# A change to a kernel

A Trainium2 kernel in Tile. Each change is traced through the code before it is run; then its result is given, and at the end why.

## The inputs

From the reference program:

~~~python
D_MODEL = 1024
BATCH = 1
SEQ = 512
DEPTH = 1
HEAD_DIM = 64
BLOCK = 128
EPS = 1e-6
NEG_INF = -1e30
SWA_Q_HEADS = 8
SWA_KV_HEADS = 2
SWA_WINDOW = 128
DIL_PATTERNS = ((128, 1), (512, 4), (2048, 16))
N_DIL = 3
DIL_HEADS = 4
SSM_GROUP = 16
SSM_GROUPS = 32
SSM_WIDTH = SSM_GROUP * SSM_GROUPS
SSM_STATE = 64
DT_MIN = 1e-3
DT_MAX = 1e-1
N_BRANCH = 3
FFN_DIM = 2816
CONV_WIDTH = 3
A_Q = SWA_Q_HEADS * HEAD_DIM
A_KV = SWA_KV_HEADS * HEAD_DIM
B_Q = N_DIL * DIL_HEADS * HEAD_DIM
B_KV = DIL_HEADS * HEAD_DIM
GATE_W = N_BRANCH * D_MODEL
IN_SPLITS = (A_Q, A_KV, A_KV, B_Q, B_KV, B_KV, SSM_WIDTH, GATE_W)
IN_WIDTH = A_Q + 2 * A_KV + B_Q + 2 * B_KV + SSM_WIDTH + GATE_W
kernel_name = "hybrid_swa_dilated_s5_gated_block"
~~~

The reference program's inputs, by name, type and shape:

~~~text
x: float32 [1, 512, 1024]
norm_mix: float32 [1, 1024]
w_in: float32 [1, 1024, 5632]
attn_sinks: float32 [1, 8]
ssm_lambda_re: float32 [1, 32, 64]
ssm_lambda_im: float32 [1, 32, 64]
ssm_log_dt: float32 [1, 32]
ssm_b_re: float32 [1, 32, 64, 16]
ssm_b_im: float32 [1, 32, 64, 16]
ssm_c_re: float32 [1, 32, 16, 64]
ssm_c_im: float32 [1, 32, 16, 64]
ssm_d: float32 [1, 512]
w_glu: float32 [1, 512, 512]
b_glu: float32 [1, 512]
w_branch_a: float32 [1, 512, 1024]
w_branch_b: float32 [1, 256, 1024]
w_branch_c: float32 [1, 512, 1024]
w_out: float32 [1, 1024, 1024]
norm_ffn: float32 [1, 1024]
w_up: float32 [1, 1024, 5632]
conv_w: float32 [1, 3, 5632]
conv_b: float32 [1, 5632]
w_down: float32 [1, 2816, 1024]
norm_final: float32 [1024]
~~~

## The kernel

This version passes the check below. Parts that the changes do not touch are left out, as marked.

~~~python
import math
from contextlib import ExitStack
import concourse.bass as bass
import concourse.tile as tile
from concourse import mybir
from concourse._compat import with_exitstack
from concourse.masks import make_identity
F32 = mybir.dt.float32
F32R = mybir.dt.float32r
I32 = mybir.dt.int32
AF = mybir.ActivationFunctionType
ALU = mybir.AluOpType
AX = mybir.AxisListType
NWARM = 32
AUX_FIRST = (7, 11, 15, 19, 33, 35)
T = 512
DM = 1024
KD = DM // 128
NT = T // 128
FF = 2816
NF = FF // 128
EPS = 1e-6
NEG = -1e30
SCALE = 0.125
C_QA, C_KA, C_VA, C_QD, C_KD, C_VD, C_U, C_G = 0, 512, 640, 768, 1536, 1792, 2048, 2560
# ... lines 26 to 32 left out
):
    nc = tc.nc
    V, S, G, PE, SY = nc.vector, nc.scalar, nc.gpsimd, nc.tensor, nc.sync
    ctx.enter_context(tc.manual_schedule())
    const = ctx.enter_context(tc.tile_pool(name="const", bufs=1))
    st = ctx.enter_context(tc.tile_pool(name="st", bufs=4))
    hp_ = ctx.enter_context(tc.tile_pool(name="hT", bufs=1))
    yp = ctx.enter_context(tc.tile_pool(name="y8k", bufs=3))
    sl = ctx.enter_context(tc.tile_pool(name="sl", bufs=46))
    dr = ctx.enter_context(tc.tile_pool(name="dr", bufs=2, space=bass.MemoryType.DRAM))
    psp = ctx.enter_context(tc.tile_pool(name="psp", bufs=2, space=bass.MemoryType.PSUM))
    PSB = {"mm": 2, "sc": 2, "pt": 2, "o": 2}
    def slot(shape, dt=F32, name="s"):
        return sl.tile(shape, dt, tag="s", name=name)
    def y8(shape, dt=F32, name="y"):
        return yp.tile(shape, dt, tag="y8", name=name)
    def bank(tag, shape=(128, 512), name=None):
        return psp.tile(list(shape), F32, tag=tag, bufs=PSB[tag], name=name or tag)
    def cst(shape, name, dt=F32):
        return const.tile(shape, dt, name=name)
    def copy_act(o, i, scale=None):
        if scale is None:
            S.activation(o, i, AF.Copy)
        else:
            S.activation(o, i, AF.Copy, scale=scale)
    class Chunk:
        def __init__(self, loads, pieces):
            self.loads, self.defs, self.p = loads, pieces, {}
            self.own = pieces[0][2] is not None
        def load(self):
            self.raw = st.tile([128, 2048], F32, tag="raw", bufs=2, name="raw")
            for dst, src in self.loads:
                SY.dma_start(dst(self.raw), src)
        def split(self, i, hi_eng=None, lo_eng=None):
            shape, pairs, mk = self.defs[i]
            hi, lo = (mk or piece)(shape, "whi"), (mk or piece)(shape, "wlo")
            for view, src in pairs:
                r = src(self.raw)
                if hi_eng is None:
                    copy_act(view(hi), r)
                else:
                    hi_eng.tensor_copy(view(hi), r)
                (lo_eng or V).tensor_tensor(view(lo), r, view(hi).bitcast(F32), op=ALU.subtract)
            self.p[i] = (hi, lo)
    def piece(shape, tag):
        return st.tile(shape, F32R, tag=tag, name=tag)
    def full(t):
        return t
    def cols(w, c0, nl=1):
        def v(r):
            return r[:, :].rearrange("p (k n) -> p k n", n=256)
        wv = w.rearrange("(k p) n -> p k n", p=128)
        n = KD // nl
        c = Chunk([(lambda r, i=i: v(r)[:, i * n:i * n + n, :], wv[:, i * n:i * n + n, c0:c0 + 256])
                   for i in range(nl)],
                  [([128, 4, 256], [(lambda t: t[:, :, :], lambda r, i=i: v(r)[:, 4 * i:4 * i + 4, :])], None)
                   for i in range(2)])
        c.get = lambda k, a: tuple(t[:, k % 4, a * 128:a * 128 + 128] for t in c.p[k // 4])
        return c
    def qcols(w, cc):
        def v(r):
            return r[:, :].rearrange("p (k g n) -> p k g n", g=2, n=128)
        def src(r, i, j):
            return v(r)[:, 4 * i:4 * i + 4].rearrange("p k g (j d) -> p k j g d", j=2)[:, :, j, :, :]
# ... lines 97 to 106 left out
    def rows(nk, n, loads):
        pc = 1024 // nk
        def v(r):
            return r[:, :].rearrange("p (k n) -> p k n", n=n)
        c = Chunk([(lambda r, d=d: d(v(r)), s) for d, s in loads],
                  [([128, nk, pc], [(lambda t: t[:, :, :], lambda r, i=i: v(r)[:, :, i * pc:(i + 1) * pc])], None)
                   for i in range(n // pc)])
        def get(k, a):
            o = a * 128 % pc
            return tuple(t[:, k, o:o + 128] for t in c.p[a * 128 // pc])
        c.get = get
        return c
    def krows(w, k0, nk, c0, mk=None):
        def v(r):
            return r[:, 0:nk * 512].rearrange("p (k n) -> p k n", n=512)
        c = Chunk([(v, w.rearrange("(k p) n -> p k n", p=128)[:, k0:k0 + nk, c0:c0 + 512])],
                  [([128, 2, 512], [(lambda t: t[:, :, :], lambda r, i=i: v(r)[:, 2 * i:2 * i + 2, :])], None)
                   for i in range(nk // 2)] if mk is None else
                  [([128, 1, 512], [(lambda t: t[:, :, :], lambda r, i=i: v(r)[:, i:i + 1, :])], mk)
                   for i in range(nk)])
        n = 2 if mk is None else 1
        c.get = lambda k: tuple(t[:, k % n, :] for t in c.p[k // n])
        return c
    class Sum:
        def __init__(self, k0, nk, col, row):
            self.k0, self.nk, self.col, self.row = k0, nk, col, row
            self.src = w_down[0].rearrange("(k h p) n -> p k h n", h=2, p=128)
            self.defs, self.p, self.own, self.plus = [1], {}, False, None
            self.raw, self.next, self.summed = None, None, False
        def block(self, col, row):
            return self.src[:, self.k0:self.k0 + self.nk, row, col * 512:col * 512 + 512]
        def load(self):
            self.raw = raw_tile(self.nk)
            SY.dma_start(self.raw, self.block(self.col, self.row))
            if self.acc:
                G.dma_start(self.raw, self.block(*self.acc), accum_op=ADD)
        def sum(self):
            if self.plus is not None and not self.acc and not self.summed:
                V.tensor_tensor(self.raw, self.raw, self.plus.raw, op=ADD)
            self.summed = True
        def split(self, i, hi_eng=None, lo_eng=None):
            r = self.raw
            self.sum()
            hi, lo = (piece([128, 2, 512], n)[:, 0:self.nk, :] for n in ("whi", "wlo"))
            copy_act(hi, r)
            if self.next is not None and self.next.raw is not None:
                self.next.sum()
            V.tensor_tensor(lo, r, hi.bitcast(F32), op=SUB)
            self.p[0] = (hi, lo)
        def get(self, k):
            return tuple(t[:, k, :] for t in self.p[0])
    def mm3(ps, w, xh, xl, first, last):
        wh, wl = w
        PE.matmul(ps, wh, xh, start=first, stop=False)
        PE.matmul(ps, wh, xl, start=False, stop=False)
        PE.matmul(ps, wl, xh, start=False, stop=last)
    def mm3m(ps, xh, xl, w, first, last):
        wh, wl = w
        PE.matmul(ps, xh, wh, start=first, stop=False)
        PE.matmul(ps, xh, wl, start=False, stop=False)
        PE.matmul(ps, xl, wh, start=False, stop=last)
    def tile_mm(ps, w, c, nk, act, o=slice(0, T)):
        for k in range(nk):
            xh, xl = act(k)
            mm3(ps[:, o], w.get(k, c), xh[:, o], xl[:, o], k == 0, k == nk - 1)
# ... lines 172 to 175 left out
    def add(chunk, fn):
        units.append((chunk, fn))
        return len(units) - 1
    def before(u, *fns):
        plan.setdefault(u, []).extend(fns)
# ... lines 181 to 190 left out
        def load_to(n):
            while state["loaded"] < min(n, len(order)):
                if isinstance(order[state["loaded"]], Sum) and rn[0] >= 4 and not RB:
                    return
                order[state["loaded"]].load()
                state["loaded"] += 1
# ... lines 197 to 234 left out
    def emit(fn):
        if deferring[0]:
            queue.append(fn)
        else:
            fn()
    def pump(n):
        for _ in range(min(n, len(queue))):
            queue.pop(0)()
    def ts(o, i, s1, op0, s2=None, op1=None):
        if op1 is None:
            emit(lambda: V.tensor_scalar(o, i, s1, None, op0=op0))
        else:
            emit(lambda: V.tensor_scalar(o, i, s1, s2, op0=op0, op1=op1))
        return o
    def stt(o, a, s, b, op0, op1):
        emit(lambda: V.scalar_tensor_tensor(o, a, s, b, op0=op0, op1=op1))
        return o
    def tt(o, a, b, op, eng=None):
        emit(lambda: (eng or V).tensor_tensor(o, a, b, op=op))
        return o
# ... lines 255 to 262 left out
    def load_x(t):
        SY.dma_start(xa[t // 2][:, t % 2, :], x[0, t * 128:(t + 1) * 128, :])
# ... lines 265 to 293 left out
    hT = [hp_.tile([128, KD, T], F32R, tag=n, name=n) for n in ("hTh", "hTl")]
    stat = cst([128, 32], "stat")
    def rstd_of(dst, ss):
        V.tensor_scalar(dst, ss, 1.0 / DM, EPS, op0=ALU.mult, op1=ALU.add)
        G.tensor_tensor(dst, dst, mhalf.to_broadcast(list(dst.shape)), op=ALU.pow)
# ... lines 299 to 315 left out
    def square1(t):
        junk = st.tile([128, DM], F32, tag="whi", name="junk")
        S.activation(junk, xa[t // 2][:, t % 2, :], AF.Square, accum_out=stat[:, t:t + 1])
    def rstd1(t):
        rstd_of(stat[:, 4 + t:5 + t], stat[:, t:t + 1])
    def scale1(t):
        xv, rs = xa[t // 2][:, t % 2, :], stat[:, 4 + t:5 + t]
        if t % 2 == 0:
            V.tensor_scalar(xv, xv, rs, None, op0=ALU.mult)
        else:
            copy_act(xv[:, 512:], xv[:, 512:], scale=rs)
            V.tensor_scalar(xv[:, :512], xv[:, :512], rs, None, op0=ALU.mult)
    def trans1(pair, hook=lambda: None):
        to_hT(pair, [lambda k, i=i: xa[pair][:, i, k * 128:(k + 1) * 128] for i in range(2)], vcol[:, 0:8], hT,
              ("pt", "sc", "pt", "sc"), hook)
    def h_act(k):
        return hT[0][:, k, :], hT[1][:, k, :]
# ... lines 333 to 335 left out
    def u_first(c):
        for a in range(2):
            ups[c, a] = bank("mm" if c == 0 else "o")
        kh = KD // 2
        for kind, ks in ((0, range(KD)), (2, range(kh)), (1, range(KD)), (2, range(kh, KD))):
            for a in range(2):
                for k in ks:
                    w, xa_ = cu[c].get(k, a)[kind // 2], h_act(k)[kind % 2]
                    PE.matmul(ups[c, a][:, P0_], w, xa_[:, P0_], start=kind == 0 and k == 0,
                              stop=kind == 2 and k == KD - 1)
    def u_second(c):
        if c == 0:
            uT[0] = y8([128, 4, T], name="uT")
        for a in range(2):
            tile_mm(ups[c, a], cu[c], a, KD, h_act, P1_)
            copy_act(uT[0][:, 2 * c + a, :], ups[c, a])
# ... lines 352 to 357 left out
    def masks_pool():
        G.memset(maskA, 0.0)
        G.memset(maskB, 0.0)
        for m_, strict in ((maskA, 1), (maskB, 0)):
            G.affine_select(out=m_[:, 128:256], in_=m_[:, 128:256], pattern=[[-1, 128]], base=0,
                            channel_multiplier=1, compare_op=ALU.is_ge, fill=NEG)
            G.affine_select(out=m_[:, 0:128], in_=m_[:, 0:128], pattern=[[1, 128]], base=-strict,
                            channel_multiplier=-1, compare_op=ALU.is_ge, fill=NEG)
    def masks_dve():
        V.tensor_reduce(mod4, ident[:, :].rearrange("p (a b) -> p b a", b=4), axis=AX.X, op=ALU.add)
        V.tensor_scalar(mod4, mod4, -1.0, -NEG, op0=ALU.add, op1=ALU.mult)
        V.tensor_tensor(mask2[:, :].rearrange("p (a b) -> p a b", b=4),
                        maskB[:, 128:256].rearrange("p (a b) -> p a b", b=4),
                        mod4[:, None, :].to_broadcast([128, 32, 4]), op=ALU.min)
        V.tensor_scalar(nsink, sink, -1.0, None, op0=ALU.mult)
        V.tensor_reduce(i32, ident[:, :].rearrange("p (b c) -> p c b", c=32), axis=AX.X, op=ALU.add)
    cnt = [0]
    def tiny(n=16, dt=F32):
        cnt[0] += 1
        return cst([128, n], f"t{cnt[0]}", dt)[:, :]
    MUL, ADD, SUB = ALU.mult, ALU.add, ALU.subtract
    MAGIC = 12582912.0
    ex = [tiny() for _ in range(4)]
    exi = tiny(dt=I32)
    def exact_exp(o, i):
        c, k, r, p = ex
        ts(c, i, -87.0, ALU.max, 88.0, ALU.min)
        ts(k, c, 1.0 / math.log(2.0), MUL, MAGIC, ADD)
        ts(k, k, MAGIC, SUB)
        stt(r, k, -0.693359375, c, MUL, ADD)
        stt(r, k, 2.12194440e-4, r, MUL, ADD)
        ts(p, r, 1.0 / 5040.0, MUL)
        for f in (720.0, 120.0, 24.0, 6.0, 2.0, 1.0):
            stt(p, p, 1.0 / f, r, ADD, MUL)
        ts(exi, k, 127.0, ADD, 8388608.0, MUL)
        return stt(o, p, 1.0, exi.bitcast(F32), ADD, MUL)
    def exact_sincos(sn, cs, th):
        k, r, r2, s = ex
        ts(k, th, 2.0 / math.pi, MUL, MAGIC, ADD)
        ts(k, k, MAGIC, SUB)
        stt(r, k, -1.5703125, th, MUL, ADD)
        stt(r, k, -4.837512969970703125e-4, r, MUL, ADD)
# ... lines 400 to 411 left out
        ts(f, f, MAGIC, ADD)
        ts(f, f, MAGIC, SUB)
        q = stt(tiny(), f, -4.0, k, MUL, ADD)
        e1, e2, e3 = (ts(tiny(), q, float(v), ALU.is_equal) for v in (1, 2, 3))
# ... lines 416 to 427 left out
    def cmul(o, a, b, t, eng=None):
        tt(t[0], a[0], b[0], MUL, eng)
        tt(t[1], a[1], b[1], MUL, eng)
        tt(t[2], a[0], b[1], MUL, eng)
        tt(t[3], a[1], b[0], MUL, eng)
        tt(o[0], t[0], t[1], SUB, eng)
        tt(o[1], t[2], t[3], ADD, eng)
    pcol = cst([128, 48], "pcol")
# ... lines 436 to 440 left out
    def bc(v):
        return v[:, :, None].to_broadcast([128, 16, 16])
    def ssm_cols():
        pp = bank("o")
        PE.transpose(pp[:, 0:48], prow, ident[0:48, 0:48])
        V.tensor_copy(pcol, pp[:, 0:48])
    def ssm_cols2():
        pp = bank("sc")
        PE.transpose(pp[:, 0:48], vrow2, ident[0:48, 0:48])
        V.tensor_copy(vcol2, pp[:, 0:48])
        V.tensor_scalar(bglu_h, vcol2[:, 8:12], 0.5, None, op0=ALU.mult)
    def ssm_scalars():
# ... lines 453 to 468 left out
        tmp2 = tt(tiny(), nr, li, MUL)
        tt(fi, fi, tmp2, SUB)
        tt(fi, fi, den, MUL)
        tt(mag4, mag, mag, MUL)
        tt(mag4, mag4, mag4, MUL)
        deferring[0] = False
    def ssm_phase():
        ct, sq = tiny(), tiny(32)
        def csq(a):
            o = tiny(32)
            tt(sq, a, a, MUL, G)
            tt(ct, a[:, 0:16], a[:, 16:32], MUL, G)
            tt(o[:, 0:16], sq[:, 0:16], sq[:, 16:32], SUB, G)
            tt(o[:, 16:32], ct, ct, ADD, G)
            return o
# ... lines 484 to 500 left out
    def ssm_b():
        deferring[0] = True
        W.append(y8([128, 2, 4, 16, 16], name="W"))
        wt.extend(slot([128, 2, 16, 16], name="wt") for _ in range(2))
        cmul([W[0][:, i, 3] for i in range(2)], [b[:, :, :] for b in braw], [bc(fr), bc(fi)],
             [t[:, i] for t in wt for i in range(2)])
        for tau in (2, 1, 0):
            cmul([W[0][:, i, tau] for i in range(2)], [W[0][:, i, tau + 1] for i in range(2)], [bc(ar), bc(ai)],
                 [t[:, i] for t in wt for i in range(2)])
        deferring[0] = False
    def ssm_c():
        v0 = slot([128, 2, 16, 16], name="V0")
        for i in range(2):
            pb = bank("pt")
            for a in range(4):
                PE.transpose(pb[:, a * 128:(a + 1) * 128], craw[i][:, a].rearrange("r d p -> r (d p)"), ident)
            pbv = pb[:, :].rearrange("p (q g h) -> p q g h", g=2, h=16)
            for g in range(2):
                copy_act(v0[64 * g:64 * g + 64, i], pbv[64 * g:64 * g + 64, :, g, :])
        V0.extend(v0[:, i] for i in range(2))
        DI.append(slot([128, 16, 32], name="DI"))
        tt(DI[0], i32[:, None, :].to_broadcast([128, 16, 32]), dcol[:, :, None].to_broadcast([128, 16, 32]), MUL)
        for i in range(2):
            for g in range(2):
                p = slice(64 * g, 64 * g + 64)
                copy_act(V0b[i][p, :, g, :], V0[i][p], scale=None if i == 0 else -1.0)
    def ssm_cpow():
        Vw.append(y8([128, 2, 4, 16, 16], name="Vw"))
        vt = [slot([128, 2, 16, 16], name="vt") for _ in range(2)]
        prev = V0
        for k in range(4):
            nxt = [Vw[0][:, i, k] for i in range(2)]
            cmul(nxt, prev, [bc(ar), bc(ai)], [t[:, i] for t in vt for i in range(2)], G)
            prev = nxt
            if k in (2, 3):
                yield
    INJ, OB, TZ, US, BDs = {}, {}, {}, {}, []
    def expand(dst, src, j, scale=None):
        for g in range(2):
            p = slice(64 * g, 64 * g + 64)
            copy_act(dst[p, :, :, g, :], src[p].rearrange("p k (t j) h -> p t k j h", j=4)[:, :, :, j, :], scale=scale)
    def ssm_bd(j):
        for i in range(2):
            expand(BDs[j % 2][i], W[0][:, i], j)
        US[j] = slot([128, 4, 128], name="us")
        for tau in range(4):
            V.tensor_copy(US[j][32 * tau:32 * tau + 32],
                          uT[0][32 * j:32 * j + 32].rearrange("p t (c a) -> p t c a", a=4)[:, :, :, tau])
    def ssm_inj(j):
        bd = BDs[j % 2]
        INJ[j] = [slot([128, 4, 128], name="inj") for _ in range(2)]
        for i in range(2):
            pb = bank("pt")
            for t in range(4):
                PE.transpose(pb[:, t * 128:(t + 1) * 128],
                             bd[i][:, t].rearrange("p k g h -> p (k g h)"), ident)
            copy_act(INJ[j][i][:, :, :], pb[:, :].rearrange("p (t c) -> p t c", t=4))
        pk = bank("o", (128, 4, 32))
        for t in range(4):
            for i in range(2):
                PE.matmul(pk[:, t, :], bd[i][:, t].rearrange("p k g h -> p (k g h)"),
                          V0b[i][:, 4 * t + j].rearrange("p g h -> p (g h)"), start=(i == 0), stop=(i == 1))
        tz = TZ[j]
        for ti in range(4):
            for to in range(ti + 1, 4):
                b = 3 - (to - ti)
                copy_act(tz[32 * ti:32 * ti + 32, :, to, :], pk[32 * b:32 * b + 32, :, :])
        for ti in range(4):
            tt(tz[32 * ti:32 * ti + 32, :, ti, :], pk[96:128, :, :],
               DI[0][96:128].rearrange("p (t j) c -> p t j c", j=4)[:, :, j, :], ADD)
    def ssm_ob(j):
        for i in range(2):
            expand(OB[j][i], Vw[0][:, i], j, None if i == 0 else -1.0)
    yS = []
    Es, Xs, A4s = {}, {}, {}
    def ssm_e(j):
        def v(tab):
            return tab.rearrange("p (t j) b -> p t j b", j=4)[:, :, j, :]
        b = [v(t)[:, :, None, :].to_broadcast([128, 4, 8, 16]) for t in eb]
        a = [v(t)[:, :, :, None].to_broadcast([128, 4, 8, 16]) for t in ea]
        E = [slot([128, 4, 8, 16], name="E") for _ in range(2)]
        t0 = slot([128, 4, 8, 16], name="et")
        tt(E[0], b[0], a[0], MUL, G)
        tt(t0, b[1], a[1], MUL, G)
        tt(E[0], E[0], t0, SUB, G)
        tt(E[1], b[0], a[1], MUL, G)
        tt(t0, b[1], a[0], MUL, G)
        tt(E[1], E[1], t0, ADD, G)
        Es[j] = [e[:, :, :, :].rearrange("p t a b -> p (t a b)") for e in E]
        A4s[j] = slot([128, 4, 128], name="a4")
        V.tensor_copy(A4s[j], mag4.rearrange("p (t j) -> p t j", j=4)[:, :, j:j + 1].to_broadcast([128, 4, 128]))
        V.memset(A4s[j][:, :, 0:1], 0.0)
    def ssm_m1(j):
# ... lines 594 to 606 left out
        tt(zr, zr, a, ADD, G)
        tt(zi, zi, b, SUB, G)
        a4 = A4s.pop(j)[:, :, :].rearrange("p t c -> p (t c)")
        V.tensor_tensor_scan(a, a4, zr, 0.0, op0=MUL, op1=ADD)
        V.tensor_tensor_scan(b, a4, zi, 0.0, op0=MUL, op1=ADD)
        yield
        X = [slot([128, 4, 128], name="X") for _ in range(2)]
        x3 = slot([128, 512], name="xt")[:, :]
        def sh(v):
            return v.rearrange("p (t c) -> p t c", c=128)[:, :, 0:127]
# ... lines 617 to 619 left out
        tt(x3, b, Ei, MUL)
        tt(X[0][:, :, 1:128], sh(zr), sh(x3), SUB, G)
        tt(zi, a, Ei, MUL)
        tt(b, b, Er, MUL)
# ... lines 624 to 626 left out
    def ssm_m2(j):
        if not yS:
            yS.append(y8([128, 4, T], name="yS"))
        X, tz, us, ob = Xs.pop(j), TZ.pop(j), US.pop(j), OB.pop(j)
        py = bank("o", (128, 4, 128))
        for t in range(4):
            PE.matmul(py[:, t, :], tz[:, t].rearrange("p a b -> p (a b)"), us[:, t, :], start=True, stop=False)
            for i in range(2):
                PE.matmul(py[:, t, :], ob[i][:, t].rearrange("p k g h -> p (k g h)"), X[i][:, t, :],
                          start=False, stop=(i == 1))
        for tau in range(4):
            o = yS[0][32 * j:32 * j + 32].rearrange("p t (c a) -> p t c a", a=4)[:, :, :, tau]
            copy_act(o, py[32 * tau:32 * tau + 32])
    def to_nat(src, name, strided=False):
        pb = bank("pt")
        v = src[:, :].rearrange("p (i r) -> p r i", r=4) if strided else src[:, :].rearrange("p (b i) -> p b i", b=4)
        for b in range(4):
            PE.transpose(pb[:, b * 128:(b + 1) * 128], v[:, b, :], ident)
        o = slot([128, 4, 128], name=name)
        copy_act(o, pb[:, :].rearrange("p (b c) -> p b c", b=4))
        return o
    proj = {}
    def proj_unit(chunk, a, key):
        def fn():
            ps = bank("mm")
            tile_mm(ps, chunk, a, KD, h_act)
            proj[key] = slot([128, T], name="pj")
            copy_act(proj[key], ps)
        return add(chunk, fn)
    ya = []
    VA = []
    def attn_a(i):
        nk = 1 if i == 0 else 2
        k0 = 0 if i == 0 else (i - 1) * 128
        mx, nm, l, es = (cst([128, 8], f"{n}{i}") for n in ("mxA", "nmA", "lA", "esA"))
        kA = proj["kA"]
        P = {}
        for jp in range(2):
            pb = [bank("sc", (128, 2, 256)) for _ in range(2)]
            for a in range(2):
                for g in range(2):
                    p = slice(64 * g, 64 * g + 64)
                    PE.matmul(pb[g][:, a, 0:nk * 128], proj["qA", 2 * jp + a][p, i * 128:i * 128 + 128],
                              kA[p, k0:k0 + nk * 128], start=True, stop=True)
            for g in range(2):
# ... lines 672 to 693 left out
        for kb in range(nk):
# ... lines 695 to 703 left out
            for g in range(2):
                PE.matmul(po[64 * g:64 * g + 64, :], VA[0][:, k0 // 128 + kb, 64 * g:64 * g + 64], pTs[g],
                          start=(kb == 0), stop=(kb == nk - 1), skip_group_check=True)
        pov = po[:, :].rearrange("p (j q) -> p j q", j=4)
        o = slice(i * 128, i * 128 + 128)
        copy_act(ya[0][:, :, o], pov)
        tt(ya[1][:, :, o], pov, ya[0][:, :, o].bitcast(F32), SUB)
        yield
    zh, zl, yc = {}, {}, []
    GC = math.sqrt(2.0 / math.pi)
    def gelu(t):
# ... lines 715 to 723 left out
        copy_act(zh[t], y)
        tt(zl[t], y, zh[t][:, :].bitcast(F32), SUB)
        yield
    def glu_unit(chunk, t):
        def fn():
            if not yc:
                yc.extend(y8([128, 4, T], F32R, name=f"yc{i}") for i in range(2))
            ps = bank("mm")
            tile_mm(ps, chunk, t, 4, lambda k: (zh[k], zl[k]))
            a = slot([128, T], name="gl")
            S.activation(a, ps, AF.Tanh, bias=bglu_h[:, t:t + 1], scale=0.25)
            stt(a, a, 1.0, yS[0][:, t, :], ADD, MUL)
            copy_act(yc[0][:, t, :], a, scale=0.25)
            stt(yc[1][:, t, :], a, 0.25, yc[0][:, t, :].bitcast(F32), MUL, SUB)
        return add(chunk, fn)
    yb = {}
    VB = {}
    def r4(v):
        return v.rearrange("p (i r) -> p r i", r=4)
    def attn_b(hp):
        mx, nm, l = (cst([128, 3, 4, 2], f"{n}{hp}") for n in ("mxB", "nmB", "lB"))
        kB = proj["kB", hp]
        P0 = {}
        for ip in range(2):
            pb = [bank("sc", (128, 2, 256)) for _ in range(2)]
            for a in range(2):
                i = 2 * ip + a
                nk, k0 = (1, 0) if i == 0 else (2, (i - 1) * 128)
                for e in range(2):
                    p = slice(64 * e, 64 * e + 64)
                    PE.matmul(pb[e][:, a, 0:nk * 128], proj["qB", 0, hp][p, i * 128:i * 128 + 128],
                              kB[p, k0:k0 + nk * 128], start=True, stop=True)
            for e in range(2):
# ... lines 757 to 775 left out
        d1 = dr.tile([T, 4], F32, tag="d1", name="d1")
        nlp = cst([128, 4, 2, 2], f"nlpB{hp}")
        SQ = G
# ... lines 779 to 784 left out
        for g in (1, 2):
            mk = maskB[:, 128:256] if g == 1 else mask2[:, :]
            pb = [bank("sc", (128, 4, 128)) for _ in range(2)]
            for r in range(4):
                for e in range(2):
                    p = slice(64 * e, 64 * e + 64)
                    PE.matmul(pb[e][:, r, :], r4(proj["qB", g, hp][p, :])[:, r, :], r4(kB[p, :])[:, r, :],
                              start=True, stop=True)
            for e in range(2):
# ... lines 794 to 812 left out
        ew = cst([128, 3, 8], f"ewB{hp}")
        tt(ew, mn[:, None, :].to_broadcast([128, 3, 8]), nf, SUB)
        S.activation(ew, ew, AF.Exp)
        tt(lf, lf, ew, MUL)
# ... lines 817 to 820 left out
        d2 = dr.tile([T, 2], F32, tag="d2", name="d2")
# ... lines 822 to 872 left out
        copy_act(yb[hp][0], po)
        tt(yb[hp][1], po, yb[hp][0][:, :].bitcast(F32), SUB)
        yield
    m, th = {}, {}
    def gate_unit(chunk, a, b, d):
        def fn():
            ps = bank("mm")
            tile_mm(ps, chunk, a, KD, h_act)
            t = slot([128, T], name="th")
            S.activation(t, ps, AF.Tanh, scale=0.5)
            if b == 0:
                m[d] = t
            else:
                th[b, d] = t
        return add(chunk, fn)
    def gate_chunks(b):
        return [cols(w_in[0], C_G + b * DM + c * 256) for c in range(4)]
# ... lines 890 to 906 left out
    def mix(d):
        mh[d], ml[d] = slot([128, T], F32R, name="mh"), slot([128, T], F32R, name="ml")
        copy_act(mh[d], m[d], scale=0.5)
        stt(ml[d], m[d], 0.5, mh[d][:, :].bitcast(F32), MUL, SUB)
    def branch_units(nk, loads, act, b):
        n = 2048 // nk
        us_ = []
        for c in range(DM // n):
            ch = rows(nk, n, loads(c * n, n))
            for a in range(n // 128):
                us_.append(branch_unit(ch, a, nk, act, b, c * (n // 128) + a))
        return us_
# ... lines 919 to 923 left out
    def h2_act(k):
        return h2[0][:, k, :], h2[1][:, k, :]
    def residual(t, half, ps, sq):
        o = slice(half * 512, half * 512 + 512)
        v = x1[t // 2][:, t % 2, o]
        tt(v, v, ps, ADD)
        S.activation(ps, v, AF.Square, accum_out=sq[:, half * 4 + t:half * 4 + t + 1])
    def rms(t, sq):
        r = sq[:, 8 + t:9 + t]
        tt(r, sq[:, t:t + 1], sq[:, 4 + t:5 + t], ADD)
        rstd_of(r, r)
        return r
    def out_unit(chunk, pair, half, ci, last):
        def fn():
            if not x1:
                x1.extend(y8([128, 2, DM], name=f"x1{i}") for i in range(2))
                for t in range(NT):
                    SY.dma_start(x1[t // 2][:, t % 2, :], x[0, t * 128:(t + 1) * 128, :])
            toks = (2 * pair, 2 * pair + 1)
            first = ci == (0 if half == 0 else 0)
            order = [(t, k) for k in range(4) for t in toks]
            if first:
                for t in toks:
                    acc[t] = bank(("sc", "o") [half] if pair == 0 else ("sc", "mm")[half], name="acc")
            if ci == 1:
                order = [(t, k) for t in toks for k in range(4)]
            for t, k in order:
                kk = ci * 4 + k
                o = slice(t * 128, t * 128 + 128)
                mm3m(acc[t], mh[kk][:, o], ml[kk][:, o], chunk.get(k), kk == 0, kk == KD - 1)
                if kk == KD - 1:
                    residual(t, half, acc[t], ssq)
                    if last:
                        r = rms(t, ssq)
                        xs[t] = [slot([128, 512], name="xs") for _ in range(2)]
                        for hf in range(2):
                            ts(xs[t][hf], x1[t // 2][:, t % 2, hf * 512:hf * 512 + 512], r, MUL)
        return fn
    def norm2(pair, tags):
        if not h2:
            h2.extend(hp_.tile([128, KD, T], F32R, tag=n, name=n + "2") for n in ("hTh", "hTl"))
        to_hT(pair, [lambda k, x_=xs[2 * pair + i]: x_[k // 4][:, k % 4 * 128:k % 4 * 128 + 128] for i in range(2)],
              vcol2[:, 0:8], h2, tags)
    cpar = cst([128, 4, NF * 2], "cpar")
    cws = []
    def conv_load():
        for i in range(2):
            cws.append(slot([88, 128], name="cw"))
            for a in range(2):
                k = 2 * i + a
                src = conv_w[0, k] if k < 3 else conv_b[0]
                SY.dma_start(cws[i][44 * a:44 * a + 44, :], src.rearrange("(k p) -> k p", p=128))
    def conv_params():
        for i in range(2):
            pb = bank("pt")
            PE.transpose(pb[:, 0:88], cws[i], ident[0:88, 0:88])
            V.tensor_copy(cpar[:, 2 * i:2 * i + 2, :].rearrange("p a k -> p (a k)"), pb[:, 0:88])
    def conv(dst, ps, f):
        S.activation(dst, ps, AF.Identity, bias=cpar[:, 3, f:f + 1], scale=cpar[:, 2, f:f + 1])
        stt(dst[:, 1:T], ps[:, 0:T - 1], cpar[:, 1, f:f + 1], dst[:, 1:T], MUL, ADD)
        stt(dst[:, 2:T], ps[:, 0:T - 2], cpar[:, 0, f:f + 1], dst[:, 2:T], MUL, ADD)
# ... lines 985 to 997 left out
        def product():
            tt(v, v, g, MUL)
            if a and c < NP - 1:
                later.append(lambda: sums(c))
        later.append(product)
    NP, FULL = NF // 2, 5
    H, R = {}, {}
    Q0, Q1 = slice(0, 256), slice(256, 512)
    other = {}
    def store(dt=F32R):
        if other.get(dt):
            return other[dt].pop(0)
        return slot([128, T], dt, name="op")[:, :]
    def parts(key, src, view=lambda t: t):
        h, l = store(), store()
        copy_act(view(h), src)
        tt(view(l), src, view(h).bitcast(F32), SUB)
        H[key] = (h, l)
    def sums(c):
# ... lines 1017 to 1024 left out
        s5 = s6 = a21
        tt(R[c - c % 2, 4][:, Q1 if c % 2 else Q0], a11, a21, SUB)
        tt(s5, a21, a22, SUB)
        parts((c, 1), v[:, 0, :])
        tt(s6, s5, a11, SUB)
        two = lambda t: t.rearrange("p (j n) -> p j n", j=2)
        if c < FULL:
# ... lines 1032 to 1038 left out
    def late(c, i):
        o = Q0 if (c, i) == (NP - 1, 4) else slice(0, T)
        parts((c, i), R.pop((c, i))[:, o], lambda t: t[:, o])
    TOK = {"p1": (1, 0), "p5": (1, 1), "p6": (2, 0), "p4": (2, 1), "p2": (3, 0), "p3": (3, 1)}
    def tok(c, kind):
        if kind == "p7":
            key, j = (c - c % 2, 4), c % 2
        else:
            i, j = TOK[kind]
            key = (c, i)
        return tuple(t[:, j * 256:j * 256 + 256] for t in H[key])
    def up_unit(chunk, c, a, val, o, tag):
        def fn():
            if o.start == 0:
                fps[c, a, val] = bank(tag, name="up")
            tile_mm(fps[c, a, val], chunk, a, KD, h2_act, o)
            if o.stop == T:
                up_use(c, a, val)
        return fn
    gfin, x2, RB, RW, rn = [], [], [], [], [0]
    xd = dr.tile([T, DM], F32, tag="xd", bufs=1, name="xd")
    def park():
        for t in range(NT):
            SY.dma_start(xd[t * 128:(t + 1) * 128, :], x1[t // 2][:, t % 2, :])
    def down_begin():
        x2.append(hp_.tile([128, NT, DM], F32, tag="hTh", name="x2"))
        big = hp_.tile([128, 4, DM], F32, tag="hTl", name="big")
        RB.extend(big[:, j, :] for j in range(4))
    def load_x2(t):
        SY.dma_start(x2[0][:, t, :], xd[t * 128:(t + 1) * 128, :])
    def load_gfin():
        gfin.append(y8([128, 2 * DM], name="gfin")[:, 0:DM])
        SY.dma_start(gfin[0], norm_final[None, :].to_broadcast([128, DM]))
    def raw_tile(nk):
        j = rn[0] % 8
        rn[0] += 1
        if j < 4 and len(RW) <= j // 2:
            RW.append(st.tile([128, 2048], F32, tag="raw", bufs=2, name="raw"))
        t = RW[j // 2][:, j % 2 * 1024:j % 2 * 1024 + 1024] if j < 4 else RB[j - 4]
        return t.rearrange("p (k n) -> p k n", n=512)[:, 0:nk, :]
    PS = {}
    BANK = {"p1": "sc", "p5": "pt", "p6": "mm", "p4": "o", "p2": "sc", "p7": "mm", "p3": "o"}
    def xv(t, half):
        return x2[0][:, t, half * 512:half * 512 + 512]
    def add_to(t, half, ps, op=ADD):
        tt(xv(t, half), xv(t, half), ps, op)
    def square(t, half, junk):
        S.activation(junk, xv(t, half), AF.Square, accum_out=fss[:, 2 * t + half:2 * t + half + 1])
    def down_unit(blocks, kind, first, last, ts_=(0, 1)):
        def fn():
            for t in ts_:
                if first:
                    PS[kind, t] = bank(BANK[kind], name=kind)
                todo = [(ch, k0, k) for ch, k0, n in blocks for k in range(n)]
                for i, (ch, k0, k) in enumerate(todo):
                    xh, xl = (v[:, t * 128:t * 128 + 128] for v in tok(k0 + k, kind))
                    mm3m(PS[kind, t], xh, xl, ch.get(k), first and i == 0, last and i == len(todo) - 1)
                if last:
                    ends(kind, t)
        return fn
    def ends(kind, t):
        ps = PS[kind, t]
        if kind == "p1":
            es[t] = slot([128, 512], name="e")
            copy_act(es[t], ps)
            add_to(t, 0, ps)
        elif kind == "p6":
            tt(es[t], es[t], ps, ADD)
            add_to(2 + t, 0, es[t])
        elif kind == "p4":
            e, p5 = es[t], PS["p5", t]
            add_to(2 + t, 0, ps)
            slow.extend((lambda: tt(e, p5, e, SUB), lambda: add_to(t, 1, e), lambda: add_to(2 + t, 1, e)))
        elif kind == "p2":
            add_to(t, 0, ps)
            square(t, 0, ps)
        elif kind == "p3":
            if t == 1:
                part(0, 1)
                power(0)
            add_to(t, 1, ps)
            square(t, 1, ps)
            ys[t] = slot([128, 512], name="y")
            tt(ys[t], xv(t, 1), gfin[0][:, 512:], MUL)
            if t == 1:
                given(0)
                part(1, 1)
                power(1)
                given(1)
    ys = {}
    def given(t):
        ms = fss[:, 8 + t:9 + t]
        ts(ys[t], ys[t], ms, MUL)
        SY.dma_start(out[0, t * 128:(t + 1) * 128, 512:], ys[t])
        copy_act(xv(t, 0), xv(t, 0), scale=ms)
        SY.dma_start(out[0, t * 128:(t + 1) * 128, 0:512], xv(t, 0))
    def last_tokens():
        for t in (2, 3):
            add_to(t, 0, PS["p7", t - 2])
            add_to(t, 1, PS["p7", t - 2], SUB)
            square(t, 0, PS["p7", t - 2])
            square(t, 1, PS["p7", t - 2])
    def last_powers():
        for t in (2, 3):
            part(t, 0)
            part(t, 1)
            power(t)
    def first_halves():
        for t in range(2):
            part(t, 0)
            tt(xv(t, 0), xv(t, 0), gfin[0][:, 0:512], MUL)
    def scaled(t, half):
        o = slice(half * 512, half * 512 + 512)
        stt(xv(t, half), xv(t, half), fss[:, 8 + t:9 + t], gfin[0][:, o], MUL, MUL)
        SY.dma_start(out[0, t * 128:(t + 1) * 128, o], xv(t, half))
    def power(t):
        ms = fss[:, 8 + t:9 + t]
        G.tensor_tensor(ms, ms, mhalf, op=ALU.pow)
    slow = []
    es = {}
    def part(t, half):
        ms, ss = fss[:, 8 + t:9 + t], fss[:, 2 * t + half:2 * t + half + 1]
        stt(ms, ss, 1.0 / DM, epsv if half == 0 else ms, MUL, ADD)
    for j in range(4):
        OB[j] = [slot([128, 4, 4, 2, 16], name="ob") for _ in range(2)]
        TZ[j] = slot([128, 4, 4, 32], name="tz")
        for t in OB[j]:
            V.memset(t, 0.0)
        S.activation(TZ[j][:, :, :, :].rearrange("p a b c -> p (a b c)"), epsv.to_broadcast([128, 512]), AF.Copy,
                     scale=0.0)
    wup = bank("o", name="wup")
    for i in range(NWARM):
        PE.transpose(wup[:, 0:128], ident, ident)
    masks_pool()
    for i in range(2):
        V0b.append(slot([128, 16, 2, 16], name="V0b"))
        G.memset(V0b[i], 0.0)
    for j in range(2):
        BDs.append([slot([128, 4, 4, 2, 16], name="bd") for _ in range(2)])
        for i in range(2):
# ... lines 1179 to 1215 left out
    proj_unit(ch, 0, "kA")
    proj_unit(ch, 1, "vA")
    for c, ch in enumerate(gate_chunks(0)):
        for a in range(2):
            gate_unit(ch, a, 0, 2 * c + a)
    for c0, key in ((C_KD, lambda a: ("kB", a)), (C_QD, lambda a: ("qB", 0, a)), (C_VD, lambda a: ("vB", a)),
                    (C_QD + 256, lambda a: ("qB", 1, a)), (C_QD + 512, lambda a: ("qB", 2, a))):
        ch = cols(w_in[0], c0)
        for a in range(2):
            proj_unit(ch, a, key(a))
    def loads_a(c0, n):
        v = w_branch_a[0].rearrange("(g j d) n -> g d j n", g=2, j=4)
        return [(lambda r, g=g: r[64 * g:64 * g + 64, :, :], v[g][:, :, c0:c0 + n]) for g in range(2)]
    branch_units(4, loads_a, lambda k: (ya[0][:, k, :], ya[1][:, k, :]), 0)
    for c, ch in enumerate(gate_chunks(1)):
        for a in range(2):
            gate_unit(ch, a, 1, 2 * c + a)
    gc = gate_chunks(2)
    for c, ch in enumerate(gc[:2]):
        for a in range(2):
            gate_unit(ch, a, 2, 2 * c + a)
    ch = rows(4, 512, [(lambda r: r, w_glu[0].rearrange("(k p) n -> p k n", p=128))])
    for t in range(4):
        glu_unit(ch, t)
    wb = w_branch_b[0].rearrange("(k p) n -> p k n", p=128)
    branch_units(2, lambda c0, n: [(lambda r: r, wb[:, :, c0:c0 + n])], lambda k: (yb[k][0], yb[k][1]), 1)
    for c, ch in enumerate(gc[2:]):
        for a in range(2):
            gate_unit(ch, a, 2, 4 + 2 * c + a)
    wc = w_branch_c[0].rearrange("(k p) n -> p k n", p=128)
    branch_units(4, lambda c0, n: [(lambda r: r, wc[:, :, c0:c0 + n])],
                 lambda k: (yc[0][:, k, :], yc[1][:, k, :]), 2)
    u_out = len(units)
    mk = lambda shape, tag: slot(shape, F32R, name="wo")
    ko = [krows(w_out[0], 4 * (i % 2), 4, 512 * (i // 2), mk if i < 2 else None) for i in range(4)]
    for pair, half, last in ((0, 0, False), (0, 1, True), (1, 1, False), (1, 0, True)):
        for ci in range(2):
            add(ko[2 * half + ci], out_unit(ko[2 * half + ci], pair, half, ci, last))
    for u, i, n in ((63, 0, 1), (64, 0, 2), (65, 0, 3), (66, 0, 4), (66, 1, 1), (67, 1, 2), (68, 1, 3), (69, 1, 4),
                    (69, 2, 1), (70, 2, 2), (71, 3, 1), (72, 3, 2)):
        early.setdefault(u, []).append((ko[i], n))
    u_up = len(units)
    for c in range(NF // 2):
        cg, cv = cols(w_up[0], c * 256), cols(w_up[0], FF + c * 256)
        for o in ((P0_, P1_) if c == 0 else (slice(0, T),)):
            for val, ch in enumerate((cg, cv)):
                for a in range(2):
                    add(ch, up_unit(ch, c, a, val, o, ("mm", "o")[val]))
    u_down = len(units)
    SWEEPS = ((("p1", 0, 0, None), ("p5", 1, 0, "p1"), ("p6", 1, 1, "p5"), ("p4", 0, 1, "p6")),
              (("p2", 0, 1, None), ("p7", 1, 0, "p3"), ("p3", 1, 1, None)))
    GROUPS = [(0, 2), (2, 2), (4, 2), (10, 1), (6, 2), (8, 2)]
    seq = [(kind, g) for g in GROUPS for kind in range(4)]
    seq2 = [(kind, g) for g in GROUPS[:-2] for kind in range(3)] + [(k, g) for k in (1, 0, 2) for g in GROUPS[-2:]]
    sums_ = []
    for sweep, order_ in zip(SWEEPS, (seq, seq2)):
        group = {}
        seen = []
        for i, (j, (k0, n)) in enumerate(order_):
            kind, col, row, plus = sweep[j]
            ch = group[kind, k0] = Sum(k0, n, col, row)
            ch.plus = group.get((plus, k0))
            ch.acc = {"p5": (0, 0), "p7": (1, 1)}.get(kind) if (kind, k0) != ("p5", 2) else None
            left = sum(sweep[q][0] == kind for q, _ in order_[i + 1:])
            blocks, tk = [(ch, k0, n)], (0, 1)
            if kind == "p3" and left < 2:
                if left:
                    pair = blocks
                else:
                    pair += blocks
                blocks, tk = pair, (1 - left,)
            u = add(ch, down_unit(blocks, kind, kind not in seen, left == 0 or len(tk) == 1, tk))
            seen.append(kind)
            sums_.append((u, ch))
    for u, c, i in ((7, 5, 2), (8, 0, 3), (9, 1, 3), (10, 10, 2), (11, 0, 4), (12, 6, 2), (13, 7, 2), (14, 2, 3),
                    (15, 3, 3), (16, 8, 2), (17, 9, 2), (18, 2, 4), (20, 4, 3), (24, 5, 3), (26, 4, 4), (28, 10, 3),
                    (29, 10, 4), (30, 6, 4), (31, 8, 4), (32, 6, 3), (33, 7, 3), (34, 8, 3), (35, 9, 3)):
        before(u_down + u, lambda c=c, i=i: late(c, i))
    before(u_down + 38, last_tokens)
    before(u_down + 39, last_powers)
    before(u_down + 40, first_halves, lambda: scaled(2, 0))
    before(u_down + 41, lambda: scaled(2, 1), lambda: scaled(3, 0), lambda: scaled(3, 1))
    for d in range(6):
        before(u_down + 25 + d, lambda: slow.pop(0)())
    for i, (u, ch) in enumerate(sums_):
        if i:
            sums_[i - 1][1].next = ch
        for d in (2, 3):
            if i + d < len(sums_):
                early.setdefault(u, []).append((sums_[i + d][1], 1))
    early.setdefault(u_down - 1, []).append((sums_[1][1], 1))
    def st_(g):
        return lambda: next(g)
    CP = ssm_cpow()
    A = [attn_a(i) for i in range(4)]
    B = [attn_b(i) for i in range(2)]
    M = [ssm_m1(j) for j in range(4)]
    before(0, lambda: pump(99), ssm_b, lambda: pump(6), ssm_phase)
    before(1, lambda: pump(9))
    before(2, lambda: pump(9))
    before(3, lambda: ssm_bd(0))
    before(4, lambda: ssm_inj(0), lambda: ssm_bd(1), lambda: ssm_e(0), st_(CP))
    before(5, lambda: ssm_inj(1), lambda: ssm_bd(2))
    before(6, lambda: ssm_inj(2), lambda: ssm_bd(3), st_(CP), st_(A[0]))
    before(7, st_(A[0]), lambda: ssm_inj(3))
    before(8, lambda: VA.append(to_nat(proj["vA"], "VA")), lambda: ssm_ob(0), lambda: ssm_ob(1))
    before(9, st_(A[0]), st_(M[0]), lambda: ssm_ob(2))
    before(10, lambda: ssm_ob(3), st_(A[0]), st_(M[0]), st_(A[1]))
    before(11, st_(A[1]))
    before(12, lambda: ssm_m2(0), lambda: ssm_e(1))
    before(13, st_(A[1]), st_(M[1]))
    before(14, st_(A[1]), st_(M[1]), st_(A[2]))
    before(15, st_(A[1]), st_(A[2]))
    before(16, lambda: ssm_m2(1), lambda: ssm_e(2))
    before(17, st_(A[2]), st_(M[2]))
    before(18, st_(A[2]), st_(M[2]), st_(A[3]))
    before(19, st_(A[2]), st_(A[3]))
    before(20, lambda: ssm_m2(2), lambda: VB.setdefault(0, [to_nat(proj["vB", 0], "VB0")]), lambda: ssm_e(3))
    before(21, st_(A[3]), st_(M[3]), lambda: VB[0].append(to_nat(proj["vB", 0], "VB1", True)))
    before(22, st_(A[3]), st_(M[3]), lambda: VB.setdefault(1, [to_nat(proj["vB", 1], "VB0")]))
    before(23, st_(A[3]), lambda: VB[1].append(to_nat(proj["vB", 1], "VB1", True)))
    before(24, lambda: ssm_m2(3))
    for u, h in ((25, 0), (26, 0), (28, 0), (30, 0), (31, 1), (32, 1), (33, 0), (34, 1), (35, 0), (36, 0), (36, 1),
                 (37, 0), (38, 0), (39, 1), (41, 1), (42, 1), (43, 1), (44, 1)):
        before(u, st_(B[h]))
    for t in range(4):
        g = gelu(t)
        for i in range(3):
            before(37 + t + i, st_(g))
    before(27, conv_load)
    before(30, conv_params)
    before(u_out + 2, lambda: S.activation(warm, mhalf, AF.Silu))
    before(u_out + 5, lambda: norm2(0, ("pt", "o", "pt", "o")))
    before(u_up + 2, lambda: norm2(1, ("pt", "sc", "pt", "sc")))
    before(u_up + 3, park)
    before(u_down, down_begin)
    before(u_down + 5, lambda: sums(NP - 1))
    before(u_down + 23, load_gfin)
    for t in range(NT):
        before(u_down + 8 + 2 * t, lambda t=t: load_x2(t))
    run(cu[1], 2)
_INS = ['x', 'norm_mix', 'w_in', 'attn_sinks', 'ssm_lambda_re', 'ssm_lambda_im', 'ssm_log_dt', 'ssm_b_re',
        'ssm_b_im', 'ssm_c_re', 'ssm_c_im', 'ssm_d', 'w_glu', 'b_glu', 'w_branch_a', 'w_branch_b', 'w_branch_c',
        'w_out', 'norm_ffn', 'w_up', 'conv_w', 'conv_b', 'w_down', 'norm_final']
_OUTS = [((1, 512, 1024), 'float32')]
def kernel(**inputs):
    import numpy as _np
    import concourse.bacc as _bacc
    import concourse.tile as _tile
    from concourse import mybir as _mybir
# ... lines 1366 to 1368 left out
    for name in _INS:
        a = _np.ascontiguousarray(inputs[name])
        arrays[f"in_{name}_dram"] = a
        args.append(nc.dram_tensor(f"in_{name}_dram", a.shape, _mybir.dt.from_np(a.dtype), kind="ExternalInput").ap())
    for i, (shape, dtype) in enumerate(_OUTS):
        dt = _mybir.dt.from_np(_np.dtype(dtype))
        args.append(nc.dram_tensor(f"out_{i}_dram", shape, dt, kind="ExternalOutput").ap())
# ... lines 1376 to 1380 left out
~~~

## The check

Each version is built for the chip and then run in the instruction-level simulator with its race detector on. The run must end, and the outputs must be finite and agree with the reference within bounds. A version can fail by a data race, a semaphore race, a deadlock, NaN or inf, wrong values, a read of memory that it has not written, or a refusal by the build. The simulator fills memory that was never written with NaN and refuses most reads of bytes that still belong to an earlier tile. Tile gives a tile its slot at its first write; tiles of one tag take their slots in the order in which the code first writes them, while other ready work may be reordered; a deadlock over slots is found when the kernel is built. The race detector takes semaphore waits and drains, with what follows from them, as order. Queue order serves between TensorE's matmuls and transposes, except in the row-tile case below; on another engine it does not order a compute instruction's write after an earlier compute instruction's read, whatever the distance. It also counts as data races, when nothing orders them, two engines on one PSUM bank and 32-partition quadrant, reads included; two matmuls from different row tiles of one tiling mode into one bank and quadrant; and two Pool instructions in which different Q7 cores both read or both write the same 16 partitions, the cores being counted from each operand's start partition. A wait on an engine's compute instruction covers its earlier compute instructions. Most reads of SBUF or PSUM bytes last written under another tensor's name are refused, padding included.

## Change 1, to the kernel above

~~~diff
--- before.py
+++ after.py
@@ -542,6 +542,7 @@
     def ssm_bd(j):
         for i in range(2):
             expand(BDs[j % 2][i], W[0][:, i], j)
+    def ssm_us(j):
         US[j] = slot([128, 4, 128], name="us")
         for tau in range(4):
             V.tensor_copy(US[j][32 * tau:32 * tau + 32],
@@ -1113,18 +1114,13 @@
             add_to(t, 0, ps)
             square(t, 0, ps)
         elif kind == "p3":
-            if t == 1:
-                part(0, 1)
-                power(0)
             add_to(t, 1, ps)
             square(t, 1, ps)
             ys[t] = slot([128, 512], name="y")
             tt(ys[t], xv(t, 1), gfin[0][:, 512:], MUL)
-            if t == 1:
-                given(0)
-                part(1, 1)
-                power(1)
-                given(1)
+            part(t, 1)
+            power(t)
+            given(t)
     ys = {}
     def given(t):
         ms = fss[:, 8 + t:9 + t]
@@ -1132,17 +1128,15 @@
         SY.dma_start(out[0, t * 128:(t + 1) * 128, 512:], ys[t])
         copy_act(xv(t, 0), xv(t, 0), scale=ms)
         SY.dma_start(out[0, t * 128:(t + 1) * 128, 0:512], xv(t, 0))
-    def last_tokens():
-        for t in (2, 3):
-            add_to(t, 0, PS["p7", t - 2])
-            add_to(t, 1, PS["p7", t - 2], SUB)
-            square(t, 0, PS["p7", t - 2])
-            square(t, 1, PS["p7", t - 2])
-    def last_powers():
-        for t in (2, 3):
-            part(t, 0)
-            part(t, 1)
-            power(t)
+    def last_add(t, half):
+        add_to(t, half, PS["p7", t - 2], SUB if half else ADD)
+    def last_squares(t):
+        for half in range(2):
+            square(t, half, PS["p7", t - 2])
+    def last_power(t):
+        part(t, 0)
+        part(t, 1)
+        power(t)
     def first_halves():
         for t in range(2):
             part(t, 0)
@@ -1252,7 +1246,7 @@
         for ci in range(2):
             add(ko[2 * half + ci], out_unit(ko[2 * half + ci], pair, half, ci, last))
     for u, i, n in ((63, 0, 1), (64, 0, 2), (65, 0, 3), (66, 0, 4), (66, 1, 1), (67, 1, 2), (68, 1, 3), (69, 1, 4),
-                    (69, 2, 1), (70, 2, 2), (71, 3, 1), (72, 3, 2)):
+                    (69, 2, 1), (70, 2, 2), (70, 3, 2)):
         early.setdefault(u, []).append((ko[i], n))
     u_up = len(units)
     for c in range(NF // 2):
@@ -1266,7 +1260,7 @@
               (("p2", 0, 1, None), ("p7", 1, 0, "p3"), ("p3", 1, 1, None)))
     GROUPS = [(0, 2), (2, 2), (4, 2), (10, 1), (6, 2), (8, 2)]
     seq = [(kind, g) for g in GROUPS for kind in range(4)]
-    seq2 = [(kind, g) for g in GROUPS[:-2] for kind in range(3)] + [(k, g) for k in (1, 0, 2) for g in GROUPS[-2:]]
+    seq2 = [(kind, g) for g in GROUPS[:-3] for kind in range(3)] + [(k, g) for k in (1, 0, 2) for g in GROUPS[-3:]]
     sums_ = []
     for sweep, order_ in zip(SWEEPS, (seq, seq2)):
         group = {}
@@ -1291,10 +1285,12 @@
                     (15, 3, 3), (16, 8, 2), (17, 9, 2), (18, 2, 4), (20, 4, 3), (24, 5, 3), (26, 4, 4), (28, 10, 3),
                     (29, 10, 4), (30, 6, 4), (31, 8, 4), (32, 6, 3), (33, 7, 3), (34, 8, 3), (35, 9, 3)):
         before(u_down + u, lambda c=c, i=i: late(c, i))
-    before(u_down + 38, last_tokens)
-    before(u_down + 39, last_powers)
-    before(u_down + 40, first_halves, lambda: scaled(2, 0))
-    before(u_down + 41, lambda: scaled(2, 1), lambda: scaled(3, 0), lambda: scaled(3, 1))
+    for u, t in ((36, 2), (37, 3)):
+        before(u_down + u, lambda t=t: last_add(t, 0), lambda t=t: last_add(t, 1))
+        before(u_down + u + 1, lambda t=t: last_squares(t))
+        before(u_down + u + 2, lambda t=t: last_power(t))
+    before(u_down + 39, lambda: scaled(2, 0), lambda: scaled(2, 1))
+    before(u_down + 40, first_halves, lambda: scaled(3, 0), lambda: scaled(3, 1))
     for d in range(6):
         before(u_down + 25 + d, lambda: slow.pop(0)())
     for i, (u, ch) in enumerate(sums_):
@@ -1317,19 +1313,19 @@
     before(4, lambda: ssm_inj(0), lambda: ssm_bd(1), lambda: ssm_e(0), st_(CP))
     before(5, lambda: ssm_inj(1), lambda: ssm_bd(2))
     before(6, lambda: ssm_inj(2), lambda: ssm_bd(3), st_(CP), st_(A[0]))
-    before(7, st_(A[0]), lambda: ssm_inj(3))
+    before(7, st_(A[0]), lambda: ssm_inj(3), lambda: ssm_us(0))
     before(8, lambda: VA.append(to_nat(proj["vA"], "VA")), lambda: ssm_ob(0), lambda: ssm_ob(1))
     before(9, st_(A[0]), st_(M[0]), lambda: ssm_ob(2))
-    before(10, lambda: ssm_ob(3), st_(A[0]), st_(M[0]), st_(A[1]))
-    before(11, st_(A[1]))
+    before(10, lambda: ssm_ob(3), st_(A[0]), st_(A[1]), st_(M[0]))
+    before(11, st_(A[1]), lambda: ssm_us(1))
     before(12, lambda: ssm_m2(0), lambda: ssm_e(1))
     before(13, st_(A[1]), st_(M[1]))
-    before(14, st_(A[1]), st_(M[1]), st_(A[2]))
-    before(15, st_(A[1]), st_(A[2]))
+    before(14, st_(A[1]), st_(A[2]), st_(M[1]))
+    before(15, st_(A[1]), st_(A[2]), lambda: ssm_us(2))
     before(16, lambda: ssm_m2(1), lambda: ssm_e(2))
     before(17, st_(A[2]), st_(M[2]))
-    before(18, st_(A[2]), st_(M[2]), st_(A[3]))
-    before(19, st_(A[2]), st_(A[3]))
+    before(18, st_(A[2]), st_(A[3]), st_(M[2]))
+    before(19, st_(A[2]), st_(A[3]), lambda: ssm_us(3))
     before(20, lambda: ssm_m2(2), lambda: VB.setdefault(0, [to_nat(proj["vB", 0], "VB0")]), lambda: ssm_e(3))
     before(21, st_(A[3]), st_(M[3]), lambda: VB[0].append(to_nat(proj["vB", 0], "VB1", True)))
     before(22, st_(A[3]), st_(M[3]), lambda: VB.setdefault(1, [to_nat(proj["vB", 1], "VB0")]))
~~~

### Trace

1. The diff, in order:
   - `ssm_bd` loses its tail. The new `ssm_us(j)` allocates `US[j]` (tag "s", 46 slots) and reads `uT[0]` (tag "y8", 3 slots).
   - `ends`, kind "p3": `part`, `power` and `given` now run per token (`fss`, `ys`, `x2`).
   - `last_tokens` and `last_powers` become `last_add`, `last_squares` and `last_power` (p7 banks, tag "mm").
   - `early`: `ko[3]` is split to 2 pieces at 70 (tags whi/wlo, 4 slots each).
   - `seq2` sends the last three groups kind by kind, not the last two.
   - `before(u_down + 36..40)` holds the rescheduled tail.
   - `before(7..19)`: `ssm_us(0..3)` at 7, 11, 15, 19. At 10, 14 and 18 the A step of the next block comes before the M step.

2. `seq2` is enumerated. `seq` has 24 entries, at u_down+0..23. The new `seq2` gives 9 interleaved units (24..32), p7 at 33, 34, 35, p2 at 36, 37, 38 and p3 at 39, 40, 41, 18 in all as before. Does each unit have its operands in `H`? p7 at 33 needs (10,4), made before 29; 34 needs (6,4), before 30; 35 needs (8,4), before 31. p2 at 36 needs (10,3), before 28; 37 needs (6,3) and (7,3), before 32 and 33; 38 needs (8,3) and (9,3), before 34 and 35. Middle trip: 30 needs (4,3) and (5,3), before 20 and 24; 31 needs (4,4), before 26. All are in time.

3. The p3 pair: with `left` = 1 at unit 40, `pair = blocks`. At 41, `pair += blocks` changes the same list, so unit 40 does both chunks for t = 0 and unit 41 both for t = 1. The chunk of 41 is requested by `early` at 38 (i + 3). At unit 39 `left` is 2, so both tokens run normally. The start flag comes from the first p3, at unit 26. This closes.

4. The tail. p7 ends at 35. `last_add(2, *)` comes before 36, its squares before 37, its power before 38 and `scaled(2, *)` before 39. Token 3 runs one unit later, with `scaled(3, *)` before 40. The squares use the p7 bank as junk only after both adds of that token have read it. Nothing allocates tag "mm" after the p7 tiles. The slow updates of x2 end at u_down+30, before the adds.

5. Is `ms` of tokens 0 and 1 complete in `ends("p3", t)`? `square(t, 0, ps)` comes with the last p2, at unit 38. `first_halves` before 40 does `part(t, 0)` and the multiplication by `gfin`. Unit 40 then does `part(0, 1)`, `power(0)`, `given(0)`, and unit 41 the same for token 1. The order is right and the values are those of the old code.

6. `ko[3]` at 70. Counting gives 4 + 2 + 8 + 10 + 8 + 8 + 4 + 4 + 8 + 4 + 8 = 68, and with one unit of `cu[1]` before them 69 = `u_out`, if the omitted lines add that unit and four query units, which fits `VA` at 8 and `VB` at 20. Unit 71 uses `ko[2]` and 72 uses `ko[3]`. The two chunks need 2 + 2 of 4 whi slots, since `ko[0]` and `ko[1]` use `mk` slots. The splitting loop in `run` is left out, but the printed count fits.

7. `US` has to be written before its reads. `ssm_m2` pops it at 12, 16, 20, 24. M steps start at 9, 13, 17, 21, after `ssm_us` at 7, 11, 15, 19. `ssm_m1` is partly left out, but even its first step comes later. Partitions 32*tau..32*tau+31 are all covered by four copies. This closes. Tag "s" holds fewer early US tiles, which offsets the A step moved before M. The total cannot be formed because `attn_a` is partly omitted.

8. The moved read of `uT[0]` also lengthens its life. Tag "y8" has `bufs=3`. Before, the last read of `uT` was in `ssm_bd(3)`, before unit 6. Now it is in `ssm_us(3)`:
   `before(19, st_(A[2]), st_(A[3]), lambda: ssm_us(3))`.
   Who else holds y8 slots between 6 and 19? `W` is last read by `ssm_bd(3)` at 6. `Vw` is last read by `ssm_ob(3)`, first in `before(10, ...)`. `yS` is first written in `ssm_m2(0)`, before 12, and is read until `glu_unit`. So uT and yS alone need two of the three slots.

9. Where is `ya`? Its allocation is left out, so its size and place are tested from printed uses. `copy_act(ya[0][:, :, o], pov)` writes [128, 4, 128] at each 128-token slice, and `ya[0][:, k, :]` feeds a 512-token matmul. Each of ya[0] and ya[1] is thus [128, 4, 512] in 4-byte values, 8 KiB. A tag "s" slot is 2 KiB, since its largest printed shapes hold 512 floats, and hT is live while gates are computed.

10. Could they sit in `const`, or under a new tag? Per partition in bytes:
    - raw 2 × 8192 = 16384
    - whi 4 × 4096 = 16384
    - wlo 16384
    - hTh and hTl 2 × 16384 = 32768
    - y8 3 × 8192 = 24576
    - s 46 × 2048 = 94208

    The sum is 200704. The Trainium skill's SBUF page gives about 208 KiB usable, 212992 bytes, leaving 12288 before masks and other constants. Two ya tiles need 16384, so they do not fit outside the existing tags. Raw and whi/wlo are streamed through by weight chunks all this time. Only "y8" has the size and the room, as for `yc`, which is y8 with the same shape.

11. The y8 occupancy is run for the old code. After 6: Vw only. `before(10, ...)`: ob(3) ends Vw, then the fourth A[0] step writes ya[0] and ya[1], making two slots. Before 12: yS takes the third. The ya tiles are read until the last unit of branch a, then yc takes two. Three slots suffice exactly, which confirms the placement.

12. The new code: after 6, uT and Vw are held. At 10, ya[0] and ya[1] take the slots of W and Vw, so uT, ya[0] and ya[1] fill all three. Before 12, `copy_act(o, py[32 * tau:32 * tau + 32])` is the first write of yS and finds no free slot. ya must live until unit 31, so only uT can make room, and its remaining reads are `V.tensor_copy(US[j]...)` of j = 2 and 3, at 15 and 19.

13. Can those copies run ahead and free uT? `ctx.enter_context(tc.manual_schedule())` is on. The ScalarE work after the blocked copy includes the copies of proj results (`copy_act(proj[key], ps)`) and of `ya`. The Trainium skill's PSUM page says the ScalarE and VectorE queues are strict FIFO. VectorE work ahead of the copies at 15 and 19 includes `tt(ya[1][:, :, o], pov, ya[0]..., SUB)` of A[1], at 15, which waits for a ScalarE write of `ya[0]` queued behind yS. US[3] also follows, in tag "s", tiles such as proj's, whose first writer is the stuck ScalarE. The circle closes: yS waits for uT, uT for the copies, the copies for ScalarE behind yS.

14. Weighing: the tail and `seq2` rewrite hold. The fault is the lifetime of uT against a three-slot tag, met before unit 12 on every order. It rests on ya being in y8, inferred from the byte total, not read. The expected result is a slot deadlock found at build.

Verdict before the run: it deadlocks (chance of passing: 9 in 100).

### Result

The version deadlocked.

~~~text
DeadlockException: Deadlock detected!
Tile yS_1561 (needed by I-1575, InstActivation from kernel.py::55) is waiting for a slot of tag 'y8' of pool 'y8k' (bufs=3); all of that tag's slots are held by uT_558, ya0_1348, ya1_1349.
Tile raw_1690 (needed by I-1691, InstDMACopy from kernel.py::65) is waiting for a slot of tag 'raw' (without tag= or offset=, a tile's tag is its name) of pool 'st' (bufs=2); all of that tag's slots are held by raw_1422, raw_1559.
If the tiles on a line above must be live at the same time, raise bufs= for their tag or give some of them another tag.
  line 1372, in kernel: with _tile.TileContext(nc) as tc:
~~~

## Trying a fix

Steps 8, 12 and 13 found it: yS_1561 is the tile before unit 12; uT_558, ya0_1348 and ya1_1349 fill bufs=3. A repair must issue ssm_us(2) and ssm_us(3) before unit 12. Unit 11 is the latest such place, after the slot peak at unit 10.

~~~diff
--- before.py
+++ after.py
@@ -1318,13 +1318,13 @@
     before(9, st_(A[0]), st_(M[0]), lambda: ssm_ob(2))
     before(10, lambda: ssm_ob(3), st_(A[0]), st_(A[1]), st_(M[0]))
-    before(11, st_(A[1]), lambda: ssm_us(1))
+    before(11, st_(A[1]), lambda: ssm_us(1), lambda: ssm_us(2), lambda: ssm_us(3))
     before(12, lambda: ssm_m2(0), lambda: ssm_e(1))
     before(13, st_(A[1]), st_(M[1]))
     before(14, st_(A[1]), st_(A[2]), st_(M[1]))
-    before(15, st_(A[1]), st_(A[2]), lambda: ssm_us(2))
+    before(15, st_(A[1]), st_(A[2]))
     before(16, lambda: ssm_m2(1), lambda: ssm_e(2))
     before(17, st_(A[2]), st_(M[2]))
     before(18, st_(A[2]), st_(A[3]), st_(M[2]))
-    before(19, st_(A[2]), st_(A[3]), lambda: ssm_us(3))
+    before(19, st_(A[2]), st_(A[3]))
     before(20, lambda: ssm_m2(2), lambda: VB.setdefault(0, [to_nat(proj["vB", 0], "VB0")]), lambda: ssm_e(3))
     before(21, st_(A[3]), st_(M[3]), lambda: VB[0].append(to_nat(proj["vB", 0], "VB1", True)))
~~~

All reads of uT then precede yS, so its y8 slot comes free without work queued behind yS. The risk is tag "s": US[2] and US[3] again live at 14, where a step of A[2] now precedes M[1], likely two slots more. Against unit 10 of the old code, six tiles of block 0 are gone and four gates added, so the peak likely still fits in 46. The untested tail of the change remains a smaller risk. Chance of passing: 76 in 100.

The patched version passed the check.

The run confirms that `uT` is free in time for `yS`, and that tag "s" holds with all four `US` tiles early; the unit 10 peak is a guess at left-out lines. "Unit 11 is the latest such place" is false: the head of `before(12, ...)`, ahead of `ssm_m2(0)`, is later. Nor is moving the copies the only kind of repair: the message also names a larger `bufs=` or another tag, whose fit in memory was not tried. The patch cures the fault for the check, was not run on a chip, and gives up part of the deferral of `US[2]` and `US[3]`: they come at 11, not at 15 and 19, but still later than at 5 and 6 in the first kernel.

## Why change 1 failed

Under `tc.manual_schedule()` a fourth tile of a tag with `bufs=3` needs one of the three holders to be finished with, and the reads that finish it must not wait behind the tile's own first write. The rule comes from the message and the code's `bufs=3`. In the first kernel the copies inside `ssm_bd`, last called before unit 6, gave the protection. The change put the last two sets of copies from `uT` at 15 and 19, after the first write of `yS` before unit 12.

On a chip. The build stops while the instructions are being ordered, so no program exists and nothing reaches a chip.

The trace in hindsight. The verdict was right. Step 12 decided it, naming `uT`, both `ya` tiles and the waiting `yS`, as the message does. Recounted: the pools sum to 200704 bytes, 12288 are left of 212992, the two `ya` tiles need 16384, and the terms of step 6 sum to 68.

Steps 9 and 10 inferred the place of `ya`, whose allocation is left out, from its printed uses and a byte count; the message confirms tag 'y8'. Step 13 rests partly on the unprinted body of `attn_a`, and its remark on `US[3]` following tiles with a stuck ScalarE writer stays unconfirmed; the stall itself is confirmed. It did not foresee the 'raw' line, likely a consequence, since weight splits copy on ScalarE too. Steps 2 to 6 are supported by the patched version, which keeps the `seq2` order, the `last_add` tail, the order of `part`, `power` and `given`, and the `ko[3]` entry, and passes; none of these was run alone.

To carry over. When a change moves the last read of a tile later under a manual schedule, list the tiles of its tag alive at each first write in between, and check that the count, the new tile included, stays within `bufs`, or that the remaining uses of one holder do not wait behind that write.
